# A change to a kernel

A Trainium2 kernel in Tile. Each change is traced through the code before it is run; then its result is given, and at the end why.

## The inputs

From the reference program:

~~~python
D_MODEL = 1024
BATCH = 1
SEQ = 512
DEPTH = 1
MIX_WIDTH = D_MODEL
MLSTM_WIDTH = MIX_WIDTH // 2
ATTN_WIDTH = MIX_WIDTH - MLSTM_WIDTH
MLSTM_HEADS = 4
MLSTM_HEAD_DIM = MLSTM_WIDTH // MLSTM_HEADS
MLSTM_QKV_BLOCK = 4
MLSTM_CONV = 5
MLSTM_CHUNK = 64
ATTN_HEAD_DIM = 64
ATTN_HEADS = ATTN_WIDTH // ATTN_HEAD_DIM
DILATED_PATTERNS = ((128, 1), (512, 4), (2048, 16))
ATTN_BLOCK = 64
REL_BUCKETS = 32
REL_MAX_DIST = 1024
N_EXPERTS = 16
EC_CAPACITY_FACTOR = 2
D_FF_EXPERT = 2 * D_MODEL
NORM_EPS = 1e-6
N_MOD = 6
PROJ_WIDTHS = (MLSTM_WIDTH, MLSTM_WIDTH, MLSTM_HEADS, MLSTM_HEADS, MLSTM_HEADS, MLSTM_HEADS,
               ATTN_WIDTH, ATTN_WIDTH, ATTN_WIDTH)
PROJ_TOTAL = sum(PROJ_WIDTHS)
DEPTH_2 = 2
N_META = 16
CHUNK = 128
PAD = (-N_META) % CHUNK
RET_HEADS = 4
RET_DK = 48
RET_DV = 96
RET_QK = RET_HEADS * RET_DK
RET_W = RET_HEADS * RET_DV
POOL_WINDOWS = (2, 4, 8, 16)
POOL_GROUP = 64
POOL_W = len(POOL_WINDOWS) * POOL_GROUP
FOX_HEADS = 6
FOX_DH = 64
def setup_inputs(seed=0):
    out = dict(first_inputs(seed))
    for name, value in second_inputs(seed + 1).items():
        if name != "x":
            out[name + "_2"] = value
    return out
def setup_inputs(seed=0):
    import zlib
    import numpy as np
    out = dict(_drawn_inputs(seed))
    spreads = {}
    factors = {'b_ada': 2.781,
     'norm1_g': 7.167,
     'conv_b': 5.921,
     'b_igate': 8.0,
     'mlstm_norm_g': 8.0,
     'mlstm_skip': 8.0,
     'q_norm_g': 8.0,
     'k_norm_g': 8.0,
     'rel_bias': 4.047,
     'norm2_g': 7.776,
     'b_router': 8.0,
     'ln_emb_g_2': 5.21,
     'ln_emb_b_2': 5.007,
     'ret_gn_g_2': 8.0,
     'ln1_g_2': 3.84,
     'ln1_b_2': 3.758,
     'ln2_g_2': 4.111,
     'ln2_b_2': 3.891}
    for name, (base, spread) in spreads.items():
        noise = np.random.default_rng([zlib.crc32(name.encode()), seed]).standard_normal(out[name].shape)
        drawn = base * np.exp(spread * noise) if base else spread * noise
        out[name] = jnp.asarray(drawn.astype(out[name].dtype))
    for name, factor in factors.items():
        out[name] = (out[name] * factor).astype(out[name].dtype)
    return out
~~~

## The kernel

This version passes the check below. Parts that the changes do not touch are left out, as marked.

~~~python
import math
from contextlib import ExitStack
import numpy as np
import concourse.bass as bass
import concourse.bacc as bacc
import concourse.tile as tile
from concourse import mybir
from concourse.bass_utils import run_bass_kernel_spmd
F32 = mybir.dt.float32
F32R = mybir.dt.float32r
AF = mybir.ActivationFunctionType
OP = mybir.AluOpType
AX = mybir.AxisListType
PSUM = bass.MemoryType.PSUM
DRAM = bass.MemoryType.DRAM
LNEXP = "natural_log_exp_and_others"
D = 1024
T = 512
KD = 8
L2 = 528
NE = 16
CAP = 64
FE = 2048
FF = 2816
NF = 22
STEP1 = 4.0
ALPHA = 4.0 ** 0.25
NEG = -1e30
def _fm(w):
    k, m = w.shape
    return np.ascontiguousarray(
        w.reshape(k // 128, 128, m // 128, 128).transpose(2, 1, 0, 3)).reshape(m // 128, 128, k)
def _padcols(w, groups, width):
    out = np.zeros((w.shape[0], len(groups) * width), np.float32)
    for i, (a, b) in enumerate(groups):
        out[:, i * width:i * width + b - a] = w[:, a:b]
    return out
def _col(v):
    v = np.asarray(v, np.float32).reshape(-1)
    return v.reshape(-1, 128).T
class _Cols:
    def __init__(self):
        self.at, self.parts, self.n = {}, [], 0
    def add(self, name, arr):
        full = np.zeros((128, arr.shape[1]), np.float32)
        full[:arr.shape[0]] = arr
        self.at[name] = (self.n, arr.shape[1])
        self.parts.append(full)
        self.n += arr.shape[1]
    def done(self):
        return np.ascontiguousarray(np.concatenate(self.parts, axis=1))
MIX_ORDER = [0, 1, 2, 3, 4, 7, 5, 8, 6, 9, 12, 13, 14, 15, 10, 11]
GATE_ROWS = {"if": 0, "ib": 32, "ff": 64, "fb": 96}
def _bucket_consts():
    d = np.arange(1024) - 511
    n = np.abs(d)
    half, exact = 16, 8
    lr = np.log(np.maximum(n, 1).astype(np.float32) / np.float32(exact)) / np.float32(math.log(1024 / exact))
    large = np.minimum(exact + (lr * (half - exact)).astype(np.int32), half - 1)
    b = np.where(d > 0, half, 0) + np.where(n < exact, n, large)
    oh = np.zeros((33, 1024), np.float32)
    oh[b, np.arange(1024)] = 1.0
    mult = (n <= 64).astype(int) + ((n <= 256) & (n % 4 == 0)) + (n % 16 == 0)
    oh[32] = np.where(mult > 0, np.log(np.maximum(mult, 1)), NEG)
    return oh
def _host(inp):
    a = {k: np.asarray(v) for k, v in inp.items()}
    A = {}
# ... lines 69 to 83 left out
    blk = np.zeros((128, 12, 128), np.float32)
# ... lines 85 to 93 left out
        A[n] = np.ascontiguousarray(
            a[s][0].reshape(NE, 8, 128, 4, 512).transpose(0, 3, 2, 1, 4)).reshape(NE * 4, 128, 4096)
# ... lines 96 to 136 left out
    c.add("qg", np.tile(a["q_norm_g"][0], 2)[:, None])
    c.add("kg", np.tile(a["k_norm_g"][0], 2)[:, None])
# ... lines 139 to 172 left out
    A["c_slot"] = np.concatenate([np.tile(np.arange(64.0), (128, 1)), (p % 64)[:, None]], axis=1).astype(np.float32)
# ... lines 174 to 189 left out
    for g in range(4):
        r = slice(64 * (g % 2), 64 * (g % 2) + 64)
        ic[r, g // 2, :16] = 1.0 / np.minimum(np.arange(16) + 1, win[g])
        ic[r, g // 2, 16] = 1.0 / win[g]
    A["c_icnt"] = ic
    return A, c.at
def _drain(g):
    for _ in g:
        pass
_END = object()
class _Job:
    def __init__(self, keys, prep, run):
        self.keys, self.prep, self.run, self.ready, self.open = keys, prep, run, None, 1
class _Stream:
    def __init__(self, ahead):
        self.ahead, self.jobs, self.cur, self.tails, self.now = ahead, [], None, [], 0.0
        self.done = set()
    def add(self, key, prep, run):
        self.jobs.append(_Job(key if isinstance(key, list) else [key], prep, run))
    def left(self):
        return bool(self.cur or self.jobs or self.tails)
    def prep(self, n=None):
        for j in self.jobs[:self.ahead if n is None else n]:
            if j.ready is None:
                j.ready = (j.prep(),)
    def tail(self, g, job=None):
        job = job or self.cur[0]
        w = next(g, None)
        if w is not None:
            job.open += 1
            self.tails.append((self.now + w, job, g))
    def _close(self, job):
        job.open -= 1
        if job.open == 0:
            self.done.update(job.keys)
    def _one(self):
        idle = not (self.cur or self.jobs)
        for t in list(self.tails):
            if idle or t[0] <= self.now:
                self.tails.remove(t)
                self.tail(t[2], t[1])
                self._close(t[1])
                return 0.0
        if self.cur is None:
            if not self.jobs:
                return 0.0
            self.prep(1)
            j = self.jobs.pop(0)
            self.cur = (j, j.run(j.ready[0]))
            self.prep(self.ahead - 1)
        c = next(self.cur[1], _END)
        if c is _END:
            j, self.cur = self.cur[0], None
            self._close(j)
            return 0.0
        if c is None:
            return None
        self.now += c
        return c
    def step(self, us):
        while us > 0 and self.left():
            c = self._one()
            if c is None:
                return
            us -= c
    def until(self, key):
        while key not in self.done:
            if not self.left():
                raise RuntimeError(f"no job {key}")
            self._one()
    def finish(self, keep=0):
        while self.cur or len(self.jobs) > keep or (self.tails and not keep):
            self._one()
    def weave(self, g, first, us):
        self.step(first)
        while self.left():
            next(g, None)
            self.step(us)
        _drain(g)
def _pipe(units):
    live = []
    while True:
        live = [u for u in live if next(u, _END) is not _END]
        u = next(units, None)
        if u is not None:
            next(u)
            live.append(u)
        if not live:
            return
        yield
class _K:
    def __init__(self, nc, tc, A, at, out, dbg=None):
        self.nc, self.tc, self.A, self.at, self.out = nc, tc, A, at, out
        self.dbg = dbg or {}
        self.flip = 0
    def col(self, name, i=0, n=1, p=128):
        o = self.at[name][0]
        return self.cols[:p, o + i:o + i + n]
    def lnexp(self):
        self.tc.keep_in_program_order(self.nc.scalar.preload_act_table_set(LNEXP))
    def dump(self, name, ap):
        if name in self.dbg:
            self.nc.sync.dma_start(self.dbg[name], ap)
    def split_w(self, w, n):
        nc = self.nc
        hi = self.spl.tile([128, 1024], F32R, name="whi", tag="whi", bufs=self.nspl)
        lo = self.spl.tile([128, 1024], F32R, name="wlo", tag="wlo", bufs=self.nspl)
        nc.scalar.activation(hi[:, :n], w, AF.Copy)
        nc.vector.tensor_sub(lo[:, :n], w, hi[:, :n].bitcast(F32))
        return hi, lo
    def split_x(self, hi, lo, src):
        nc = self.nc
        nc.scalar.activation(hi, src, AF.Copy)
        nc.vector.tensor_sub(lo, src, hi.bitcast(F32))
    def build(self):
        nc, tc, A = self.nc, self.tc, self.A
        with ExitStack() as ctx:
            self.cp = ctx.enter_context(self.pool("cp"))
            self.dr = ctx.enter_context(tc.tile_pool(name="dr", bufs=1, space=DRAM))
            self.h = self.cp.tile([128, KD, L2], F32, name="h")
# ... lines 310 to 320 left out
    def pool(self, name, **k):
        return self.tc.tile_pool(name=name, bufs=1, reuse_waits="tile", **k)
    def consts(self):
        nc, A = self.nc, self.A
        self.cols = self.cp.tile([128, A["cols"].shape[1]], F32, name="cols")
        nc.scalar.dma_start(self.cols, A["cols"])
        self.ident = self.cp.tile([128, 128], F32, name="ident")
        nc.scalar.dma_start(self.ident, A["c_ident"])
        self.ones = self.cp.tile([128, 128], F32, name="ones")
        nc.vector.memset(self.ones, 1.0)
        self.eps6 = self.cp.tile([128, 1], F32, name="eps6")
        nc.vector.memset(self.eps6, 1e-6)
        self.eps5 = self.cp.tile([128, 1], F32, name="eps5")
        nc.vector.memset(self.eps5, 1e-5)
        self.mod = self.cp.tile([128, 48], F32, name="mod")
        self.zero32 = self.cp.tile([128, 1], F32, name="zero")
        nc.vector.memset(self.zero32, 0.0)
    def rsqrt(self, r, x, scale, eps, c=1.0, tmp=None):
        nc = self.nc
        t = self.wk("rs")[:r.shape[0], :r.shape[1]] if tmp is None else tmp
        eps, ev = eps
        nc.scalar.activation(t, x, AF.Ln, bias=eps, scale=scale)
        nc.scalar.activation(r, t, AF.Exp, scale=-0.5)
        nc.scalar.activation(t, r, AF.Square)
        nc.vector.scalar_tensor_tensor(t, x, ev / scale, t, op0=OP.add, op1=OP.mult)
        nc.vector.tensor_scalar(t, t, -0.5 * scale * c, 1.5 * c, op0=OP.mult, op1=OP.add)
        nc.vector.tensor_mul(r, r, t)
    def affine(self, i, scale, g):
        self.nc.vector.scalar_tensor_tensor(self.am[:, 8 * i:8 * i + 8], self.mod[:, scale:scale + 8], 1.0, g,
                                            op0=OP.add, op1=OP.mult)
    def first_mixer(self, ctx, mid, keep):
        nc, A, h = self.nc, self.A, self.h
        ident, ones, mod = self.ident, self.ones, self.mod
        xs = lambda k: h[:, k, 16:L2]
        pool = lambda n, c=ctx, **k: c.enter_context(self.pool(n, **k))
        rp = pool("rr", keep)
        rr = rp.tile([128, 512], F32, name="rr")
        self.slot = rp.tile([128, 65], F32, name="slot")
        nc.scalar.dma_start(self.slot, A["c_slot"])
        wr = rp.tile([128, 8, 16], F32, name="wr")
        nc.scalar.dma_start(wr, A["wr"])
        self.br = rp.tile([16, 1], F32, name="br")
        nc.scalar.dma_start(self.br, A["br"])
        mix = self.h2 = pool("mix", mid).tile([128, 8, 512], F32, name="mix")
        am = self.am = self.cp.tile([128, 16], F32, name="am")
        self.rp, self.ringcols, self.rbufs = pool("rp1"), 2048, 4
# ... lines 367 to 370 left out
        inner = ExitStack()
        p1 = pool("p1", inner)
        self.pw, self.wkw, self.nwk = pool("pw1", inner), 512, 15
        pw = self.pw
        S = self.S = _Stream(2)
        wk, sps, dps = self.wk, self.sps, self.dps
        t8 = lambda name: p1.tile([128, 4, 520], F32, name=name, tag="t8", bufs=3)
        tsl = [slice(128 * t, 128 * t + 128) for t in range(4)]
        xn = [t8("xn0"), t8("xn1")]
        for j in range(2):
            nc.sync.dma_start(xn[j][:, :, :512], A["xT"][:, 4 * j:4 * j + 4])
        xnk = lambda k: xn[k // 4][:, k % 4, :512]
        blk = p1.tile([128, 12, 128], F32, name="blk")
        nc.scalar.dma_start(blk, A["blk"])
        trif = p1.tile([128, 2, 128], F32, name="trif")
        nc.scalar.dma_start(trif, A["c_trif"])
        blk64 = p1.tile([128, 128], F32, name="blk64")
        nc.scalar.dma_start(blk64, A["c_blk64"])
        sc = p1.tile([128, 8, 32], F32, name="sc")
        nc.vector.memset(sc, 0.0)
        sg = p1.tile([128, 8], F32, name="sgc")
        nc.scalar.activation(sg, self.col("c", 0, 8), AF.Sigmoid)
        nc.vector.tensor_mul(sc[:, :, 0], sg, self.col("c", 0, 8))
        def ada(n, spare=False):
            def prep():
                if spare:
                    w = mix.rearrange("p a b -> p (a b)")
                    ws = [w[:, :2048], w[:, 2048:]]
                else:
                    ws = [self.ring() for _ in range(2)]
                for half, w in enumerate(ws):
                    nc.sync.dma_start(w, A["wada"][n, :, 2048 * half:2048 * half + 2048])
                return ws
            def rest(ps):
                row = wk("adarow")
                nc.scalar.activation(row, ps, AF.Copy)
                yield 2.0
                pc = sps()
                for q in range(4):
                    nc.tensor.transpose(pc[:, tsl[q]], row[:, tsl[q]], ident)
                m = mod[:, 4 * n:4 * n + 4]
                nc.vector.tensor_reduce(m, pc.rearrange("p (q j c) -> p q j c", q=4, j=4)[:, :, :, 0], AX.X, OP.add)
                nc.vector.tensor_add(m, m, self.col("b_ada", 4 * n, 4))
            def run(ws):
                ps = dps()
                for half in range(2):
                    for j in range(4):
                        nc.tensor.matmul(ps[32 * j:32 * j + 32], sc[:, 4 * half + j], ws[half][:, 512 * j:512 * j + 512],
                                         start=(half == 0), stop=(half == 1))
                    yield 0.9
                S.tail(rest(ps))
            S.add(("ada", n), prep, run)
        for n in (0, 2, 1, 3):
            ada(n, n >= 2)
        S.prep()
        ss = self.ops()
        for k in range(8):
            sq = wk("sq")
            nc.scalar.activation(sq, xnk(k), AF.Square)
            nc.tensor.matmul(ss, ones, sq, start=(k == 0), stop=(k == 7))
        self.lnexp()
        r = wk("r")
        nc.scalar.activation(r, ss, AF.Ln, bias=self.eps6, scale=1.0 / D)
        nc.scalar.activation(r, r, AF.Exp, scale=-0.5)
        for k in range(8):
            nc.vector.tensor_mul(xnk(k), xnk(k), r)
        X = tuple(xp.tile([128, 8, 512], F32R, name="x" + p, tag="x" + p) for p in ("hi", "lo"))
        M = p1.tile([36, 512], F32, name="M")
        acol = p1.tile([128, 4, 36], F32, name="acol")
        gcol = p1.tile([128, 4, 36], F32, name="gcol")
        cache = {}
        def dense(m, ev, *a):
            def prep():
                c, j = divmod(m + 1, 2)
                if m == 0 or j == 0:
                    w = cache[c] = self.ring()
                    if m == 0:
                        nc.sync.dma_start(w[:, 1024:], A["win"][0])
                    else:
                        nc.sync.dma_start(w.rearrange("p (m c) -> p m c", m=2), A["win"][m:m + 2].rearrange("m p c -> p m c"))
                return self.split_w(cache[c][:, 1024 * j:1024 * j + 1024], 1024)
            def run(pc):
                ps = dps()
                yield from self.mmh(ps, slice(0, 512), [(pc, k, k, 128) for k in range(8)], X)
                S.tail(ev(ps, *a))
            S.add(("in", m), prep, run)
        def ev_gates(ps):
            G, f, af, lf, R2 = wk("G")[:36], wk("f")[:36], wk("af")[:36], wk("lf")[:36], wk("R2")[:100]
            nc.vector.tensor_scalar(G, ps[0:36], self.col("b_igate", p=36), None, op0=OP.add)
            nc.vector.tensor_scalar(f, ps[64:100], self.col("b_fgate", p=36), None, op0=OP.add)
            nc.vector.scalar_tensor_tensor(af, f, -1.0, f, op0=OP.mult, op1=OP.max)
            nc.scalar.activation(af, af, AF.Exp, scale=-1.0)
            nc.scalar.activation(af, af, AF.Ln, bias=1.0)
            nc.vector.scalar_tensor_tensor(lf, f, 0.0, af, op0=OP.min, op1=OP.subtract)
            nc.vector.memset(R2, 0.0)
            nc.vector.memset(M, 0.0)
            z = self.zero32
            for r, st in ((slice(0, 4), 1), (slice(32, 36), -1)):
                nc.vector.tensor_tensor_scan(f[r, ::st], lf[r, ::st], z[r].to_broadcast([4, 512]), 0.0, OP.add, OP.add)
                nc.vector.tensor_sub(R2[r], G[r], f[r])
                nc.vector.tensor_tensor_scan(M[r, ::st], R2[r, ::st], z[r].to_broadcast([4, 512]), 0.0, OP.max, OP.max)
                nc.vector.scalar_tensor_tensor(R2[64 + r.start:64 + r.stop], f[r], -1.0, M[r], op0=OP.mult, op1=OP.subtract)
            yield 14.0
            pt = sps()
            for t in range(4):
                nc.tensor.transpose(pt[:, 128 * t:128 * t + 100], R2[:, tsl[t]], ident[:100, :100])
            ptv = pt.rearrange("p (t c) -> p t c", t=4)
            nc.vector.tensor_copy(acol, ptv[:, :, 0:36])
            nc.vector.tensor_copy(gcol, ptv[:, :, 64:100])
# ... lines 480 to 484 left out
        vtv = vflat.rearrange("p (t g c) -> p t g c", t=4, g=4)
        def ev_xm(ps, i):
            nc.scalar.activation(xm[:, i, 2:514], ps, AF.Copy)
            cv, sv = wk("cv"), wk("sv")
            cw = lambda j: self.col("conv_w", 5 * i + j)
            nc.vector.tensor_scalar(cv, xm[:, i, 0:512], cw(0), self.col("conv_b", i), op0=OP.mult, op1=OP.add)
            for j in range(1, 5):
# ... lines 492 to 502 left out
        def ev_o(ps, i):
            nc.scalar.activation(mix[:, i], ps, AF.Sigmoid)
            return
            yield
# ... lines 507 to 522 left out
        def values(c):
            def prep():
                w = self.ring()
                nc.sync.dma_start(w, A["winv"][c])
                return [self.split_w(w[:, 1024 * j:1024 * j + 1024], 1024) for j in range(2)]
            def run(pcs):
                if "v" not in at:
                    at["v"] = t8("v")
                for t in range(4):
                    ps = dps()
                    for k in range(8):
                        a, b = pcs[k // 4]
                        o = slice(256 * (k % 4), 256 * (k % 4) + 256)
                        nc.tensor.matmul(ps[:, :256], X[0][:, k, tsl[t]], a[:, o], start=(k == 0), stop=False)
                        nc.tensor.matmul(ps[:, :256], X[0][:, k, tsl[t]], b[:, o], start=False, stop=False)
                        nc.tensor.matmul(ps[:, :256], X[1][:, k, tsl[t]], a[:, o], start=False, stop=(k == 7))
                        yield 0.32
                    nc.scalar.activation(at["v"][:, t, 256 * c:256 * c + 256], ps[:, :256], AF.Copy)
            S.add(("v", c), prep, run)
        rest = list(range(4, 12))
        def adas(n=1):
            for _ in range(n):
                if rest:
                    ada(rest.pop(0))
        bd = self.dr.tile([8, 1024], F32, name="bd")
        def relative(_):
            relb = p1.tile([33, 8], F32, name="relb")
            nc.scalar.dma_start(relb, A["relb"])
            for j in range(2):
                o = slice(512 * j, 512 * j + 512)
                bkt = wk("bkt")
                nc.scalar.dma_start(bkt[:33], A["c_bucket"][:, o])
                ps = sps()
                nc.tensor.matmul(ps[:8], relb, bkt[:33], start=True, stop=True)
                beta = wk("beta")
                nc.vector.tensor_copy(beta[:8], ps[:8])
                nc.scalar.dma_start(bd[:, o], beta[:8])
                yield 0.5
            strip(0)
        dense(0, ev_gates)
        for i in range(4):
            dense(1 + i, ev_xm, i)
            if i == 1:
                adas()
        S.add("rel", lambda: None, relative)
        for i in range(4):
            dense(5 + i, ev_o, i)
            if i % 2:
                adas()
        for i in range(4):
            dense(9 + 2 * i, ev_qk, i, "q")
            dense(10 + 2 * i, ev_qk, i, "k")
            adas()
            if i in (0, 2):
                values(i // 2)
        adas(16)
        for c in range(2):
            S.until(("ada", c))
            S.until(("ada", 2 + c))
            s = slice(4 * c, 4 * c + 4)
            nc.vector.scalar_tensor_tensor(am[:, s], mod[:, 8 + 4 * c:12 + 4 * c], 1.0, self.col("n1", 4 * c, 4), op0=OP.add, op1=OP.mult)
            for k in range(4 * c, 4 * c + 4):
                x = xnk(k)
# ... lines 586 to 590 left out
        def head(g):
            q, k = wk("mq"), wk("mk")
            ps = sps()
            nc.tensor.matmul(ps, blk[:, g], xc[:, g, :512], start=True, stop=True)
            nc.scalar.activation(q, ps, AF.Copy)
            ps = sps()
            nc.tensor.matmul(ps, blk[:, 4 + g], xc[:, g, :512], start=True, stop=True)
            nc.scalar.activation(k, ps, AF.Copy, scale=128 ** -0.5)
            qkh[g] = q, k, wk("hs"), pw.tile([128, 4], F32, name="ms", tag="ms", bufs=3)
        def rec_unit(g, t):
            q, k, hs, ms = qkh[g]
            mb = sps()[:, :256]
            for d in range(2):
                r = 32 * d + g
                nc.tensor.matmul(mb[:, tsl[d]], ident[0:36, r:r + 1].to_broadcast([36, 128]), M[:, tsl[t]], start=True, stop=True)
            ps = sps()
            for J in range(4):
                nc.tensor.matmul(ps[:, tsl[J]], k[:, tsl[J]], q[:, tsl[t]], start=True, stop=True)
            wt = pw.tile([128, 640], F32, name="wt", tag="wt", bufs=3)
            blks = [(0, J) for J in range(t + 1)] + [(1, J) for J in range(t, 4)]
            for n, (d, J) in enumerate(blks):
                if J == t:
                    r = 32 * d + g
                    nc.vector.scalar_tensor_tensor(wt[:, 128 * n:128 * n + 128], mb[:, tsl[d]], acol[:, J, r:r + 1], trif[:, d],
                                                   op0=OP.subtract, op1=OP.max)
            for n, (d, J) in enumerate(blks):
# ... lines 617 to 629 left out
            dn = pw.tile([128, 2], F32, name="dn", tag="dn", bufs=4)
# ... lines 631 to 655 left out
        def rec_units():
            self.lnexp()
            nc.scalar.activation(gcol, gcol, AF.Exp)
            head(0)
            for g in range(4):
                for t in range(4):
                    yield rec_unit(g, t)
                    if t == 2 and g < 3:
                        head(g + 1)
        po_ = {}
        strips = {}
        def strip(pr):
            if pr < 4 and pr not in strips:
                strips[pr] = []
                for hh in range(2):
                    s_ = pw.tile([128, 896], F32, name="strip", tag="strip", bufs=4)
                    b = bd[2 * pr + hh:2 * pr + hh + 1]
                    nc.scalar.dma_start(s_, bass.AP(tensor=b.tensor, offset=b.offset, ap=[[1, 128], [1, 896]]))
                    strips[pr].append(s_)
        def att_unit(pr, t):
# ... lines 676 to 680 left out
            for hh in range(2):
                lg, mx = wk("lg"), pw.tile([128, 4], F32, name="mx", tag="mx", bufs=8)
# ... lines 683 to 693 left out
            PT = []
# ... lines 695 to 717 left out
        def att_units():
            for pr in range(4):
                S.until(("in", 10 + 2 * pr))
                S.until(("v", pr // 2))
                for t in range(4):
                    if t == 1:
                        strip(pr + 1)
                    yield att_unit(pr, t)
        S.until(("in", 8))
        active = [_pipe(att_units()), _pipe(rec_units())]
        order, Y = [], None
        wraw = []
        halves = [slice(0, 256), slice(256, 512)]
        def wout(m, rs):
            def run(pc):
                ps = dps()
                n = slice(rs[0].start, rs[-1].stop)
                yield from self.mmh(ps, n, [(pc, k, k, 128) for k in range(8)], Y, order)
                for r in rs:
                    x = xs(m)[:, r]
                    nc.vector.scalar_tensor_tensor(x, ps[:, r.start - n.start:r.stop - n.start], mod[:, 16 + m:17 + m], x,
                                                   op0=OP.mult, op1=OP.add)
                    S.tail(square(m, r))
            S.add(("out", m), lambda: self.split_w(wraw[m // 2][:, 1024 * (m % 2):1024 * (m % 2) + 1024], 1024), run)
        def small():
            return sqp.tile([128, 256], F32, name="sq2", tag="sq2", bufs=2)
# ... lines 744 to 759 left out
        while active or (S.left() and Y is None):
# ... lines 761 to 764 left out
            if not S.left() and Y is None:
                Y = tuple(xp.tile([128, 8, 512], F32R, name="y" + p, tag="x" + p) for p in ("hi", "lo"))
# ... lines 767 to 791 left out
    def router(self, ctx):
        nc, A, h2, ident = self.nc, self.A, self.h2, self.ident
        self.dump("h2T", h2)
        p1 = ctx.enter_context(self.pool("q1"))
        sps = self.sps
        tsl = [slice(128 * t, 128 * t + 128) for t in range(4)]
        lgT = p1.tile([16, 512], F32, name="lgT")
# ... lines 799 to 803 left out
        af_ = p1.tile([128, 4, 16], F32, name="aff")
        m4 = p1.tile([128, 4], F32, name="m4")
# ... lines 806 to 814 left out
        self.aff = self.ep.tile([16, 512], F32, name="affT")
        self.posm = self.ep.tile([16, 512], F32, name="posm")
        wk = p1.tile([16, 512], F32, name="wk")
        nc.vector.tensor_copy(wk, pa[:16])
        nc.scalar.activation(self.aff, pa[:16], AF.Copy)
        tok = self.tok = self.ep.tile([128, 4, 1024], F32, name="tok")
# ... lines 821 to 826 left out
        m8 = p1.tile([16, 8], F32, name="m8")
# ... lines 828 to 830 left out
        sel = p1.tile([16, 512], F32, name="sel")
# ... lines 832 to 840 left out
        self.pos = self.ep.tile([128, 4, 16], F32, name="pos")
        nc.vector.tensor_copy(self.pos, pp[:, :64].rearrange("p (t e) -> p t e", t=4))
    def open_experts(self, keep):
        self.er = [keep.enter_context(self.pool("er", side="right"))]
    def experts(self, ctx):
        nc, tc, A = self.nc, self.tc, self.A
# ... lines 847 to 849 left out
        def load(name, i):
            i_ = self.turn % 8 >= 5
            self.turn += 1
            w = self.er[i_].tile([128, 4096], F32, name="ew", tag="ew", bufs=3 if i_ else 5)
            nc.sync.dma_start(w, A[name][i])
            return w
        xins = {}
        self.turn = 0
        def gather(p):
            xins[p] = pw.tile([128, 8, 128], F32, name="xin", bufs=2)
            oh = pw.tile([128, 4, 2, 64], F32, name="oh", bufs=1)
            nc.vector.tensor_tensor(oh, self.slot[:, None, None, :64].to_broadcast([128, 4, 2, 64]),
                                    self.pos[:, :, 2 * p:2 * p + 2, None].to_broadcast([128, 4, 2, 64]), op=OP.is_equal)
            for c in range(2):
                ps = pm.tile([128, 4, 128], F32, name="sc", bufs=2)
# ... lines 865 to 874 left out
        def up(e, n):
            wg, wu = load("wg", 4 * e + n), load("wu", 4 * e + n)
            ps = pm.tile([128, 512], F32, name="gu", bufs=2)
            for k in range(8):
                x = xins[e // 2][:, k, 64 * (e % 2):64 * (e % 2) + 64]
                o = slice(512 * k, 512 * k + 512)
                nc.tensor.matmul(ps[0:64], x, wg[:, o], start=(k == 0), stop=(k == 7))
                nc.tensor.matmul(ps[64:128], x, wu[:, o], start=(k == 0), stop=(k == 7))
            gu = pw.tile([128, 512], F32, name="gus", bufs=2)
            nc.scalar.activation(gu, ps, AF.Copy)
            return gu
        def down(e, n, gu, py):
            wd = load("wd", 4 * e + n)
            pt = pm.tile([128, 4, 128], F32, name="gt", bufs=1)
            for j in range(4):
                nc.tensor.transpose(pt[:, j], gu[:, 128 * j:128 * j + 128], ident)
            sg = pw.tile([128, 4, 64], F32, name="sg", bufs=2)
            nc.scalar.activation(sg, pt[:, :, 0:64], AF.Silu)
            hd = pw.tile([128, 4, 64], F32, name="hd", bufs=2)
# ... lines 894 to 900 left out
        def onehot(e):
            bc = lambda src: (ident[0:16, e:e + 1].to_broadcast([16, 128]), src)
            pa = pm.tile([128, 512], F32, name="bc", bufs=1)
            nc.tensor.matmul(pa, *bc(self.aff), start=True, stop=True)
            ab = pw.tile([128, 512], F32, name="ab", bufs=1)
            nc.scalar.activation(ab, pa, AF.Copy)
            pb = pm.tile([128, 512], F32, name="bc", bufs=1)
            nc.tensor.matmul(pb, *bc(self.posm), start=True, stop=True)
            og = ogs[e] = pw.tile([128, 512], F32, name="og", bufs=3)
            nc.vector.scalar_tensor_tensor(og, pb, self.slot[:, 64:65], ab, op0=OP.is_equal, op1=OP.mult)
        def scatter(es):
            for k in (0, 4, 1, 5, 2, 6, 3, 7):
                s = slice(64 * (k // 4), 64 * (k // 4) + 64)
                ps = pm.tile([128, 512], F32, name="sc", bufs=2)
                for i, e in enumerate(es):
                    nc.tensor.matmul(ps, ys[e][s, 128 * (k % 4):128 * (k % 4) + 128], ogs[e][s], start=(i == 0), stop=(i == len(es) - 1))
                nc.vector.scalar_tensor_tensor(h[:, k, 16:], ps, self.mod[:, 40 + k:41 + k], h[:, k, 16:], op0=OP.mult, op1=OP.add)
        def finish(e, py):
            y = ys[e] = pw.tile([128, 512], F32, name="y", bufs=3)
            nc.scalar.activation(y, py, AF.Copy)
            if e >= NE - 2:
                scatter([e])
            elif e % 2:
                scatter([e - 1, e])
        gather(0)
        prev, pys = None, {}
        for e, n in [(e, n) for e in range(NE) for n in range(4)] + [(None, None)]:
            gu = up(e, n) if e is not None else None
            if prev is not None:
                pe, pn, pg = prev
                if pn == 0:
                    pys[pe] = pm.tile([128, 512], F32, name="py", bufs=2)
# ... lines 933 to 941 left out
    def second(self, ctx):
        nc, tc, A = self.nc, self.tc, self.A
# ... lines 944 to 952 left out
        for n in ("c_perm", "c_tri", "c_gam", "c_ttri", "c_tsel", "c_icnt", "poolw"):
            self.cst[n] = self.xp.tile(list(A[n].shape), F32, name=n)
            nc.scalar.dma_start(self.cst[n], A[n])
        S = self.S = _Stream(2)
        R = self.halves(0)
# ... lines 958 to 960 left out
        X = self.xt("q", 8)
# ... lines 962 to 964 left out
        for l in range(2):
            t0 = 16 if l else 0
            R = self.halves(t0)
            M = self.mixer(l, X, ln)
# ... lines 969 to 977 left out
            X = Xn
            X, ln = self.ffn(l, X, R, ln)
        _drain(ln)
    def halves(self, t0):
        return [slice(t0, t0 + 256), slice(t0 + 256, L2)]
    def xt(self, n, k):
        return tuple(self.xp.tile([128, k, L2], F32R, name=n + p, tag=n + p) for p in ("hi", "lo"))
    def ring(self):
        return self.rp.tile([128, self.ringcols], F32, name="ring", tag="ring", bufs=self.rbufs)
    def dps(self):
        return self.pm.tile([128, 512], F32, name="d", tag="d", bufs=self.nps["d"])
    def sps(self):
        return self.pm.tile([128, 512], F32, name="s", tag="s", bufs=self.nps["s"])
    def ops(self):
        return self.pm.tile([128, 512], F32, name="o", tag="o", bufs=self.nps["o"])
    def wk(self, name="wk"):
        return self.pw.tile([128, self.wkw], F32, name=name, tag="wk", bufs=self.nwk)
    def mmh(self, ps, r, ks, X, order=None):
        nc = self.nc
        n = r.stop - r.start
        for i in range(len(ks)):
            while order is not None and len(order) <= i:
                yield None
            (hi, lo), j, k, p = ks[i if order is None else order[i]]
            a, b = hi[:p, 128 * j:128 * j + 128], lo[:p, 128 * j:128 * j + 128]
            nc.tensor.matmul(ps[:, :n], a, X[0][:p, k, r], start=(i == 0), stop=False)
            nc.tensor.matmul(ps[:, :n], a, X[1][:p, k, r], start=False, stop=False)
            nc.tensor.matmul(ps[:, :n], b, X[0][:p, k, r], start=False, stop=(i == len(ks) - 1))
            yield 3 * n / 2400.0
    def resid(self, m, r, ps, alpha):
        x = self.h[:, m, r]
        if alpha is None:
            self.nc.vector.tensor_add(x, x, ps)
        else:
            self.nc.vector.scalar_tensor_tensor(x, x, alpha, ps, op0=OP.mult, op1=OP.add)
# ... lines 1013 to 1028 left out
    def norm(self, g, b, r, X):
        nc, h = self.nc, self.h
        n = r.stop - r.start
        s1, s2 = self.stats[r.start]
        p1, p2 = self.sps()[:, :n], self.sps()[:, :n]
        nc.tensor.matmul(p1, self.ones, s1, start=True, stop=True)
        nc.tensor.matmul(p2, self.ones, s2, start=True, stop=True)
        mu, var = self.wk("mu")[:, :n], self.wk("var")[:, :n]
        nc.scalar.activation(mu, p1, AF.Copy, scale=1.0 / D)
        nc.scalar.activation(var, p1, AF.Square, scale=1.0 / D)
        nc.vector.scalar_tensor_tensor(var, p2, 1.0 / D, var, op0=OP.mult, op1=OP.subtract)
# ... lines 1040 to 1059 left out
    def wout(self, l, r, M):
        nc, A, S = self.nc, self.A, self.S
        order = [4, 5, 6, 7, 8, 0, 1, 2, 3]
        def job(m):
            def prep():
                w = self.ring()
                nc.sync.dma_start(w[:, :1152], A["wout2"][l, m])
                return [self.split_w(w[:, :1024], 1024), self.split_w(w[:, 1024:1152], 128)]
            def run(pcs):
                ps = self.dps()[:, :r.stop - r.start]
                yield from self.mmh(ps, r, [(pcs[k // 8], k % 8, k, 96 if k < 4 else 128) for k in order], M)
                self.resid(m, r, ps, ALPHA)
                self.stat(m, r)
            S.add(("wout", l, r.start, m), prep, run)
        for m in range(8):
            job(m)
    def mixer(self, l, X, ln):
        nc, A, cst, S = self.nc, self.A, self.cst, self.S
        ident, ones = self.ident, self.ones
        xp = self.xp
        R = self.halves(0)
        M = self.xt("p", 9)
# ... lines 1082 to 1085 left out
        def weights(m):
            c, j = divmod(MIX_ORDER.index(m), 2)
            if c not in cache:
                w = self.ring()
                nc.sync.dma_start(w.rearrange("p (m c) -> p m c", m=2), A["win2"][l, 2 * c:2 * c + 2].rearrange("m p c -> p m c"))
                cache[c] = w
            return self.split_w(cache[c][:, 1024 * j:1024 * j + 1024], 1024)
        def dense(ms, ev, between=None):
            def prep():
                return {m: weights(m) for m in ms}
            def run(pcs):
                for r in R:
                    for m in ms:
                        ps = self.dps()[:, :r.stop - r.start]
                        yield from self.mmh(ps, r, [(pcs[m], k, k, 128) for k in range(8)], X)
                        ev(m, ps, r)
                        if between:
                            between(m, r)
            S.add(ms, prep, run)
# ... lines 1105 to 1110 left out
        def ev_ret(m, ps, r):
            if r.start == 0:
                qk[m] = xp.tile([128, L2], F32, name="rqk", tag="rqk", bufs=4)
# ... lines 1114 to 1131 left out
        VT = self.h.rearrange("p a b -> p (a b)")[:, :3840].rearrange("p (t c) -> p t c", t=5)
        def values(c):
            def prep():
                w = self.ring()
                nc.sync.dma_start(w, A["winv2"][l, c])
                return [self.split_w(w[:, 1024 * j:1024 * j + 1024], 1024) for j in range(2)]
            def run(pcs):
                for t in range(5):
                    ps = self.dps()
                    n, ts = nt[t], tsl[t]
                    for k in range(8):
                        a, b = pcs[k // 4]
                        o = slice(256 * (k % 4), 256 * (k % 4) + 256)
                        nc.tensor.matmul(ps[:n, :256], X[0][:, k, ts], a[:, o], start=(k == 0), stop=False)
                        nc.tensor.matmul(ps[:n, :256], X[0][:, k, ts], b[:, o], start=False, stop=False)
                        nc.tensor.matmul(ps[:n, :256], X[1][:, k, ts], a[:, o], start=False, stop=(k == 7))
                        yield 0.32
                    nc.scalar.activation(VT[:n, t, 256 * c:256 * c + 256], ps[:n, :256], AF.Copy)
            S.add(("v", c), prep, run)
        graw = {}
        def ev_gate(m, ps, r):
            if r.start == 0:
                graw[m - 12] = self.wk("graw")[:96, :L2]
            nc.scalar.activation(graw[m - 12][:, r], ps[:96], AF.Copy)
        fqk = {}
        def ev_fox(m, ps, r):
            if r.start == 0:
                fqk[m] = xp.tile([128, L2], F32, name="fqk", tag="fqk", bufs=6)
            nc.scalar.activation(fqk[m][:, r], ps, AF.Copy, scale=0.125 if m < 7 else 1.0)
        ubs = {}
        def ev_pool(m, ps, r):
            if r.start == 0:
                ubs[m] = self.wk("ub")
                nc.gpsimd.memset(ubs[m][:, 0:16], 0.0)
            nc.scalar.activation(ubs[m][:, 16 + r.start:16 + r.stop], ps, AF.Copy)
        def pool(i):
            ub = ubs[10 + i]
            ic = cst["c_icnt"]
            prev, sums = ub, []
            for step in ((1, 2) if i == 0 else (1, 2, 4, 8)):
                s_ = self.wk("ws")
                nc.vector.tensor_add(s_[:, 2 * step:], prev[:, 2 * step:], prev[:, step:544 - step])
                sums.append(s_)
                prev = s_
            y = self.wk("wy")
            for half, s_ in ((0, sums[-2]), (1, sums[-1])):
                r = slice(64 * half, 64 * half + 64)
                nc.vector.scalar_tensor_tensor(y[r, 16:L2], s_[r, 32:544], ic[r, i, 16:17], ub[r, 32:544], op0=OP.mult, op1=OP.subtract)
                nc.vector.tensor_mul(y[r, :16], s_[r, 16:32], ic[r, i, :16])
                nc.vector.tensor_sub(y[r, :16], y[r, :16], ub[r, 16:32])
            yield
            for r in R:
                ps = self.sps()[:, :r.stop - r.start]
                nc.tensor.matmul(ps, cst["poolw"][:, 2 * l + i], y[:, r], start=True, stop=True)
                t = self.wk("pl")[:, :r.stop - r.start]
                nc.scalar.activation(t, ps, AF.Copy, scale=self.col(f"ps{l}", i))
                self.split_x(M[0][:, 4 + i, r], M[1][:, 4 + i, r], t)
            yield
# ... lines 1190 to 1203 left out
        xtail = self.pw.tile([96, 64], F32, name="gt", tag="gt")
# ... lines 1205 to 1249 left out
        def ret_gate(hd, x):
            S.until(12 + hd)
            y = graw[hd]
            nc.scalar.activation(y, y, AF.Silu)
            self.lnexp()
            g = self.col(f"gn{l}", hd, p=96)
            nc.vector.scalar_tensor_tensor(y[:, :512], x, g, y[:, :512], op0=OP.mult, op1=OP.mult)
            nc.vector.scalar_tensor_tensor(y[:, 512:], xtail[:, 16 * hd:16 * hd + 16], g, y[:, 512:], op0=OP.mult, op1=OP.mult)
            self.split_x(M[0][:96, hd], M[1][:96, hd], y)
# ... lines 1259 to 1277 left out
        def softmax(lgs, mxs):
            for mx in mxs:
                nc.vector.tensor_scalar(mx[:, 1:2], mx[:, 0:1], -1.0, None, op0=OP.mult)
            for lg, mx in zip(lgs, mxs):
                nc.scalar.activation(lg, lg, AF.Exp, bias=mx[:, 1:2], accum_out=mx[:, 2:3])
            for lg, mx in zip(lgs, mxs):
                nc.vector.reciprocal(mx[:, 3:4], mx[:, 2:3])
                nc.vector.tensor_scalar(lg, lg, mx[:, 3:4], None, op0=OP.mult)
        def small():
            return self.pw.tile([128, 4], F32, name="mx", tag="mx", bufs=8)
        def cbcast(sel, n):
            cb = self.wk("cb")[:n, :L2]
            for r in R:
                pc = self.sps()[:n, :r.stop - r.start]
                nc.tensor.matmul(pc, sel, cum[:, r], start=True, stop=True)
                nc.scalar.activation(cb[:, r], pc, AF.Copy)
            return cb
        foxo, foxcb = {}, {}
        def unit(pr, i):
# ... lines 1297 to 1312 left out
            PT = []
# ... lines 1314 to 1402 left out
        def pooling():
            for i in range(2):
                S.until(10 + i)
                yield from pool(i)
        first = [True]
        def between(m, r):
            if first[0]:
                first[0] = False
                _drain(ln)
# ... lines 1412 to 1444 left out
    def ffn(self, l, X, R, ln):
        nc, A, S = self.nc, self.A, self.S
        parts = [(0, 8), (8, 15), (15, 22)]
        def up(f, f0, H, between):
            def prep():
                w = self.ring()
                nc.sync.dma_start(w.rearrange("p (m c) -> p m c", m=2), A["w13"][l, f].rearrange("m p c -> p m c"))
                return [self.split_w(w[:, 1024 * j:1024 * j + 1024], 1024) for j in range(2)]
            def run(pcs):
                for r in R:
                    n = r.stop - r.start
                    pab = []
                    for j in range(2):
                        ps = (self.dps() if j else self.sps())[:, :n]
                        yield from self.mmh(ps, r, [(pcs[j], k, k, 128) for k in range(8)], X)
                        pab.append(ps)
                        if between:
                            between()
                    s = self.wk("fs")[:, :n]
                    nc.scalar.activation(s, pab[0], AF.Silu)
                    nc.vector.tensor_mul(s, s, pab[1])
                    self.split_x(H[0][:, f - f0, r], H[1][:, f - f0, r], s)
            S.add(("up", l, f), prep, run)
        def down(m, f0, f1, H, rs, pi):
            nk = f1 - f0
            def prep():
                w = self.ring()
                nc.sync.dma_start(w[:, :128 * nk], A["w2"][l, m, :, 128 * f0:128 * f1])
                return self.split_w(w[:, :128 * nk], 128 * nk)
            def run(pc):
                for r in rs:
                    ps = self.dps()[:, :r.stop - r.start]
                    yield from self.mmh(ps, r, [(pc, k, k, 128) for k in range(nk)], H)
                    self.resid(m, r, ps, None if pi else ALPHA)
                    if pi == len(parts) - 1:
                        self.stat(m, r)
            S.add(("down", l, pi, rs[0].start, m), prep, run)
        done = [False]
        def between():
            if not done[0]:
                done[0] = True
                _drain(ln)
        for pi, (f0, f1) in enumerate(parts):
            H = self.xt("p", 9)
# ... lines 1489 to 1503 left out
def _build(nc, tc, A, at, out, dbg=None):
    _K(nc, tc, A, at, out, dbg).build()
def kernel(**inputs):
    arrays, at = _host(inputs)
    nc = bacc.Bacc("TRN2", target_bir_lowering=False, num_devices=1)
    A = {k: nc.dram_tensor(f"in_{k}", v.shape, mybir.dt.from_np(v.dtype), kind="ExternalInput").ap()
         for k, v in arrays.items()}
    out = nc.dram_tensor("out_0", (128, KD, T), F32, kind="ExternalOutput").ap()
    with tile.TileContext(nc) as tc:
        _build(nc, tc, A, at, out)
    r = run_bass_kernel_spmd(nc, [{f"in_{k}": v for k, v in arrays.items()}], core_ids=[0])
    o = r.results[0]["out_0"]
    return np.ascontiguousarray(o.transpose(2, 1, 0)).reshape(1, T, D)
~~~

## The check

Each version is built for the chip and then run in the instruction-level simulator with its race detector on. The run must end, and the outputs must be finite and agree with the reference within bounds. A version can fail by a data race, a semaphore race, a deadlock, NaN or inf, wrong values, a read of memory that it has not written, or a refusal by the build. The simulator fills memory that was never written with NaN and refuses most reads of bytes that still belong to an earlier tile. Tile gives a tile its slot at its first write; tiles of one tag take their slots in the order in which the code first writes them, while other ready work may be reordered; a deadlock over slots is found when the kernel is built.

## Change 1, to the kernel above

~~~diff
--- before.py
+++ after.py
@@ -356,11 +356,8 @@
         rp = pool("rr", keep)
         rr = rp.tile([128, 512], F32, name="rr")
         self.slot = rp.tile([128, 65], F32, name="slot")
-        nc.scalar.dma_start(self.slot, A["c_slot"])
         wr = rp.tile([128, 8, 16], F32, name="wr")
-        nc.scalar.dma_start(wr, A["wr"])
         self.br = rp.tile([16, 1], F32, name="br")
-        nc.scalar.dma_start(self.br, A["br"])
         mix = self.h2 = pool("mix", mid).tile([128, 8, 512], F32, name="mix")
         am = self.am = self.cp.tile([128, 16], F32, name="am")
         self.rp, self.ringcols, self.rbufs = pool("rp1"), 2048, 4
@@ -381,16 +378,10 @@
             nc.sync.dma_start(xn[j][:, :, :512], A["xT"][:, 4 * j:4 * j + 4])
         xnk = lambda k: xn[k // 4][:, k % 4, :512]
         blk = p1.tile([128, 12, 128], F32, name="blk")
-        nc.scalar.dma_start(blk, A["blk"])
         trif = p1.tile([128, 2, 128], F32, name="trif")
-        nc.scalar.dma_start(trif, A["c_trif"])
         blk64 = p1.tile([128, 128], F32, name="blk64")
-        nc.scalar.dma_start(blk64, A["c_blk64"])
         sc = p1.tile([128, 8, 32], F32, name="sc")
         nc.vector.memset(sc, 0.0)
-        sg = p1.tile([128, 8], F32, name="sgc")
-        nc.scalar.activation(sg, self.col("c", 0, 8), AF.Sigmoid)
-        nc.vector.tensor_mul(sc[:, :, 0], sg, self.col("c", 0, 8))
         def ada(n, spare=False):
             def prep():
                 if spare:
@@ -412,7 +403,7 @@
                 nc.vector.tensor_reduce(m, pc.rearrange("p (q j c) -> p q j c", q=4, j=4)[:, :, :, 0], AX.X, OP.add)
                 nc.vector.tensor_add(m, m, self.col("b_ada", 4 * n, 4))
             def run(ws):
-                ps = dps()
+                ps = sps()
                 for half in range(2):
                     for j in range(4):
                         nc.tensor.matmul(ps[32 * j:32 * j + 32], sc[:, 4 * half + j], ws[half][:, 512 * j:512 * j + 512],
@@ -420,14 +411,18 @@
                     yield 0.9
                 S.tail(rest(ps))
             S.add(("ada", n), prep, run)
-        for n in (0, 2, 1, 3):
-            ada(n, n >= 2)
+        ada(0)
+        ada(2, True)
         S.prep()
         ss = self.ops()
         for k in range(8):
             sq = wk("sq")
             nc.scalar.activation(sq, xnk(k), AF.Square)
             nc.tensor.matmul(ss, ones, sq, start=(k == 0), stop=(k == 7))
+            if k == 3:
+                sg = p1.tile([128, 8], F32, name="sgc")
+                nc.scalar.activation(sg, self.col("c", 0, 8), AF.Sigmoid)
+                nc.vector.tensor_mul(sc[:, :, 0], sg, self.col("c", 0, 8))
         self.lnexp()
         r = wk("r")
         nc.scalar.activation(r, ss, AF.Ln, bias=self.eps6, scale=1.0 / D)
@@ -446,6 +441,8 @@
                     w = cache[c] = self.ring()
                     if m == 0:
                         nc.sync.dma_start(w[:, 1024:], A["win"][0])
+                        for x, n in ((blk, "blk"), (trif, "c_trif"), (blk64, "c_blk64"), (self.slot, "c_slot"), (wr, "wr"), (self.br, "br")):
+                            nc.scalar.dma_start(x, A[n])
                     else:
                         nc.sync.dma_start(w.rearrange("p (m c) -> p m c", m=2), A["win"][m:m + 2].rearrange("m p c -> p m c"))
                 return self.split_w(cache[c][:, 1024 * j:1024 * j + 1024], 1024)
@@ -453,7 +450,20 @@
                 ps = dps()
                 yield from self.mmh(ps, slice(0, 512), [(pc, k, k, 128) for k in range(8)], X)
                 S.tail(ev(ps, *a))
-            S.add(("in", m), prep, run)
+            if m > 1:
+                S.add(("in", m), prep, run)
+                return
+            def run1(pc):
+                state.extend([pc, dps()])
+                yield from self.mmh(state[1], slice(0, 512), [(pc, k, k, 128) for k in range(4)], X, part=0)
+            def run2(_):
+                pc, ps = state
+                yield from self.mmh(ps, slice(0, 512), [(pc, k, k, 128) for k in range(4, 8)], X, part=1)
+                S.tail(ev(ps, *a))
+            state = []
+            S.add(("in1", m), prep, run1)
+            late.append(lambda: S.add(("in", m), lambda: None, run2))
+        late = []
         def ev_gates(ps):
             G, f, af, lf, R2 = wk("G")[:36], wk("f")[:36], wk("af")[:36], wk("lf")[:36], wk("R2")[:100]
             nc.vector.tensor_scalar(G, ps[0:36], self.col("b_igate", p=36), None, op0=OP.add)
@@ -560,7 +570,12 @@
                 yield 0.5
             strip(0)
         dense(0, ev_gates)
-        for i in range(4):
+        dense(1, ev_xm, 0)
+        ada(1)
+        ada(3, True)
+        for f in late:
+            f()
+        for i in range(1, 4):
             dense(1 + i, ev_xm, i)
             if i == 1:
                 adas()
@@ -992,7 +1007,7 @@
         return self.pm.tile([128, 512], F32, name="o", tag="o", bufs=self.nps["o"])
     def wk(self, name="wk"):
         return self.pw.tile([128, self.wkw], F32, name=name, tag="wk", bufs=self.nwk)
-    def mmh(self, ps, r, ks, X, order=None):
+    def mmh(self, ps, r, ks, X, order=None, part=None):
         nc = self.nc
         n = r.stop - r.start
         for i in range(len(ks)):
@@ -1000,9 +1015,9 @@
                 yield None
             (hi, lo), j, k, p = ks[i if order is None else order[i]]
             a, b = hi[:p, 128 * j:128 * j + 128], lo[:p, 128 * j:128 * j + 128]
-            nc.tensor.matmul(ps[:, :n], a, X[0][:p, k, r], start=(i == 0), stop=False)
+            nc.tensor.matmul(ps[:, :n], a, X[0][:p, k, r], start=(i == 0 and part != 1), stop=False)
             nc.tensor.matmul(ps[:, :n], a, X[1][:p, k, r], start=False, stop=False)
-            nc.tensor.matmul(ps[:, :n], b, X[0][:p, k, r], start=False, stop=(i == len(ks) - 1))
+            nc.tensor.matmul(ps[:, :n], b, X[0][:p, k, r], start=False, stop=(i == len(ks) - 1 and part != 0))
             yield 3 * n / 2400.0
     def resid(self, m, r, ps, alpha):
         x = self.h[:, m, r]
~~~

### Trace

1. The diff, in order.
 - `first_mixer`: the DMAs of `slot`, `wr`, `br`, `blk`, `trif` and `blk64` go, and the `sg` sigmoid and `sc[:, :, 0]` product go from their early place.
 - `ada.run`: its PSUM tile comes from `sps()` (tag "s") instead of `dps()` (tag "d").
 - The job loop becomes `ada(0)`, `ada(2, True)`. Jobs 1 and 3 are queued later.
 - `sg` and the `sc` product are now written at k == 3 of the sum-of-squares loop.
 - `dense.prep` for m == 0 now issues the six constant DMAs on the scalar queue.
 - `dense` with m of 0 or 1 is split into `run1` (k 0..3) and `run2` (k 4..7), holding one "d" tile in `state`.
 - Queue order becomes in1(0), in1(1), ada 1, ada 3, in 0, in 1, in 2 and so on.
 - `mmh` gains `part`, which alters the start and stop flags.

2. Constants. `prep` of in1(0) is reached through `self.prep(self.ahead - 1)` when ada 2 becomes current, or by `S.prep(1)` at the latest. The consumers printed are `head` (`blk`), `rec_unit` (`trif`), `gather` and `onehot` (`self.slot`), all written later in program order. Names match: `A["blk"]`, `A["c_trif"]`, `A["c_blk64"]`, `A["c_slot"]`, `A["wr"]`, `A["br"]` are the keys that the removed lines used. Consumers in omitted lines cannot be judged, but `S.until(("in", 8))` puts the printed attention and recurrence work after this prep.

3. Does `sc` get its data before ada 0 reads it? `S.prep()` only issues weight DMAs. The matmuls are in `run`, first stepped by `S.until(("ada", 0))`, after the k loop. The memset of `sc` stays before the k == 3 product. That closes it.

4. Accumulation flags. Trips of `run1`: i = 0 gives start True; i = 3 gives stop False with `part=0`. Trips of `run2`: i = 0 gives start False with `part=1`; i = 3 gives stop True. The slice `ks` carries its own k (4..7) and j, so the right X planes and weight columns are named. The "d" bank belongs to that group alone while it is open. By the Trainium skill's PSUM page, a start clears the bits of its bank in the written quadrants only, so a start in another bank leaves the partial sum alone.

5. Ring slots. With `self.rbufs` 4: ada 0 takes slots 0 and 1, `cache[0]` takes 2, `cache[1]` takes 3, and ada 1 takes 0 and 1. ada 2 and ada 3 use `mix`. In 2 has divmod(3, 2) = (1, 1), so it reads `cache[1]` in slot 3, still held because its next ring allocation is not before in 3. That closes without a clash. The counts of "d", "s" and split buffers are in omitted lines.

6. The main question is who writes X before `run1` reads it. X is allocated after `r`, and the only place left for its writes is the `for c in range(2)` loop (lines 586 to 590 omitted), after `S.until(("ada", c))` and `S.until(("ada", 2 + c))`. For c = 0 nothing has yet written X, so neither `until` may step a job that reads it.

7. Run the stream clock in the old order 0, 2, 1, 3, in 0.
 - ada 0 yields 0.9 twice: now = 1.8. `S.tail(rest(ps))` receives 2.0, so its tail is due at 3.8.
 - ada 2: now = 3.6, tail due at 5.6.
 - ada 1 first yield: now = 4.5; ada 0's tail fires. Second yield: 5.4, own tail due 7.4.
 - ada 3 first yield: 6.3; ada 2's tail fires and the c = 0 loop body writes planes 0..3.
 - ada 3 ends at 7.2, tail due 9.2. In 0 then runs k = 0, 1, 2, 3, at 7.84, 8.48, 9.12, 9.76, and the tail fires. Only planes 0..3 are read, which are written. The old order is safe by ada 1 and ada 3 filling the delay.

8. Run the new order.
 - ada 0 ends at 1.8, tail due 3.8. ada 2 ends at 3.6, tail due 5.6.
 - `until(("ada", 0))` still holds, since 3.8 > 3.6. `_one` computes `idle = not (self.cur or self.jobs)`, which is False because jobs are queued, so no tail is forced.
 - `self.cur is None`, so `self.jobs.pop(0)` gives in1(0), and `next(self.cur[1], _END)` enters `run1`.
 - `run1` takes `dps()` and enters `mmh`, whose first trip issues `nc.tensor.matmul(ps[:, :n], a, X[0][:p, k, r], ...)` with k = 0, then `X[1][:p, 0, r]`, before the first yield. now = 4.24.
 - ada 0's tail fires. `until(("ada", 2))` needs 5.6: k = 1 brings 4.88, k = 2 brings 5.52, k = 3 brings 6.16. Then ada 2's tail fires.
 - All twelve matmuls of in1(0) are therefore written into the program before the first write of X.

9. Could a dependency repair this? Tile orders a read behind writes that precede it in the code. Here no write of `xhi` or `xlo` precedes; the later `split_x`-style write becomes a write after a read. Tile also gives X its slot at the first write, which has not happened. `order` is None in this call, so the `yield None` guard does not hold the read back either. Is there an earlier writer under that name? X is created just above `M`, and the printed lines between create only small tiles and closures; `S` is not stepped there. Lines 480 to 484 are omitted, but the first `until` belongs to the c loop, whose text the diff leaves unchanged. The read is of memory not written.

10. The c = 1 half, briefly. The same clock applies after ada 3: its tail is due 2.0 after its end, and the next job is in 0, whose `run2` reads planes 4..7 before c = 1 writes them. This is a second instance of the same fault, met later.

11. Weighing. Flags, constants, `sc` and ring slots hold on the printed lines. The read of X by in1(0) before any write follows from host-side ordering, so it is the same on every schedule and comes first; the planes 4..7 case comes after it. The forecast is a read of unwritten tile memory, reported at build or as the NaN-filled read in simulation.

Verdict before the run: it reads memory that it has not written, or goes out of bounds (chance of passing: 4 in 100).

### Result

The version read memory that it had not written, or went out of bounds.

~~~text
RuntimeError: Attempt to read data for sbuf tensor xhi_162 (id: 38) accessed memory that's uninitialized
~~~

## Trying a fix

Steps 6 and 8 found this: `xhi_162` is `X[0]`, read by `run1` of in1(0) before the c = 0 loop. Step 10's case, `run2` of in 0, needs the same cure. Each half must wait for its two ada jobs while the stream clock still advances.

~~~diff
--- before.py
+++ after.py
@@ -454,8 +454,13 @@
                 S.add(("in", m), prep, run)
                 return
+            def planes(c):
+                while not {("ada", c), ("ada", 2 + c)} <= S.done:
+                    yield 0.5
             def run1(pc):
+                yield from planes(0)
                 state.extend([pc, dps()])
                 yield from self.mmh(state[1], slice(0, 512), [(pc, k, k, 128) for k in range(4)], X, part=0)
             def run2(_):
+                yield from planes(1)
                 pc, ps = state
                 yield from self.mmh(ps, slice(0, 512), [(pc, k, k, 128) for k in range(4, 8)], X, part=1)
~~~

The second `until` of each pass returns as soon as both ada keys are in `S.done`, so the loop body writes that half of X before a guarded job resumes. Yielding 0.5, not None, lets `now` reach the tails' due times, so `until` cannot spin. Queue order and the split stay. The left-out lines 586 to 590 likely do not step `S`. The remaining risk is the unseen "d" and "s" counts, with two "d" tiles held across ada 1 and 3. Chance of passing: 85 in 100.

The patched version passed the check.

The run confirms that both halves of X are written before the split jobs read them; the patched version was not run on a chip. This cures the fault and keeps the queue order and the split. It gives up only the overlap that was unsafe: no job is traced while a guard waits. The forecast guessed that lines 586 to 590 do not step `S`. No run tested either guard alone.

## Why change 1 failed

What decides it is program order: a read finds only what earlier code has written. `_one` holds a tail until `t[0] <= self.now` while anything is queued, and pops the next job meanwhile.

Before the change nothing in the stream held the jobs that read X until it was written. The two-yield jobs ada 1 and ada 3 filled the first delay, and in 0 had reached only k = 3 when the second half's tail came due.

By the code, a chip would multiply whatever bytes lay there (not run).

The trace in hindsight. The trace's forecast was right. Steps 7 and 8 decided it, and their clock values recount correctly.

Step 5 is false in "its next ring allocation is not before in 3": `adas()` at i == 1 queues ada 4 between in 2 and in 3, and ada 4 allocates two ring tiles. The conclusion survives, since in 2's split is issued before ada 4's prep.

The second instance in step 10 recounts too: ada 3 ends at 12.32 with its tail due at 14.32, while in 0 reaches 14.88, so planes 4 to 7 would be read first. The patched version lacks it, because `planes(1)` holds `run2` until ada 1 and ada 3 are done.

Steps 6, 8 and 9 rest on left-out lines for the place of the X writes; the message settles that the tile was unwritten at the read.

To carry over. When jobs are reordered in a stream whose tails wait on a cost clock, recount the clock for each `until` that precedes a buffer's writes, and check that no job can read a part of that buffer that those writes are still to fill while the awaited tail is pending.
